# A change to a kernel

A Trainium2 kernel in raw Bass. Each change is traced through the code before it is run; then its result is given, and at the end why.

## The inputs

From the reference program:

~~~python
D_MODEL = 1024
BATCH = 1
SEQ = 256
DEPTH = 2
CTX_LEN = 256
GRID_W = 64
N_MIXERS = 2
N_HEADS = 16
N_KV_HEADS = 4
HEAD_DIM = D_MODEL // N_HEADS
KV_GROUP = N_HEADS // N_KV_HEADS
ROPE_PAIRS_PER_AXIS = HEAD_DIM // 4
ROPE_THETA = 10000.0
Q_BLOCK = 128
CONV_WIDTH = 31
CONV_PAD = CONV_WIDTH // 2
D_FF = (((8 * D_MODEL + 2) // 3 + 255) // 256) * 256
N_CONV_LAYERS = (DEPTH + N_MIXERS - 1) // N_MIXERS
N_ATTN_LAYERS = DEPTH // N_MIXERS
N_MOD = 6
EPS = 1e-6
HEAD_DIM_2 = 64
ROPE_DIMS = HEAD_DIM_2 // 4
ROPE_THETA_2 = 500000.0
CONV_W = 3
CONV_WIDTH_2 = 512
DIFF_HEADS = 4
DIFF_V_DIM = 2 * HEAD_DIM_2
NSA_HEADS = 8
NSA_GROUPS = 2
NSA_HPG = NSA_HEADS // NSA_GROUPS
CMP_BLOCK = 32
CMP_STRIDE = 16
SEL_BLOCK = 64
SEL_TOPK = 16
N_LOCAL_SEL = 2
WINDOW = 512
PHI_HIDDEN = 128
BRANCH_WIDTH = 512
N_BRANCHES = 3
D_FF_2 = 2816
ALPHA = (2 * DEPTH) ** 0.25
BETA = (8 * DEPTH) ** -0.25
LN_EPS = 1e-5
NEG = -1e30
BIG = 1e30
D_IN = sum(COL_SIZES)
def setup_inputs(seed=0):
    out = dict(first_inputs(seed))
    for name, value in second_inputs(seed + 1).items():
        if name != "x":
            out[name + "_2"] = value
    return out
def setup_inputs(seed=0):
    import zlib
    import numpy as np
    out = dict(_drawn_inputs(seed))
    spreads = {}
    factors = {'conv_b_pw1': 8.0,
     'conv_b_dw': 7.356,
     'conv_ln_b': 8.0,
     'conv_b_pw2': 6.771,
     'attn_q_g': 8.0,
     'attn_k_g': 8.0,
     'diff_subln_2': 8.0,
     'nsa_cmp_pos_2': 7.119,
     'ffn_conv_b_2': 6.073}
    for name, (base, spread) in spreads.items():
        noise = np.random.default_rng([zlib.crc32(name.encode()), seed]).standard_normal(out[name].shape)
        drawn = base * np.exp(spread * noise) if base else spread * noise
        out[name] = __import__('jax').numpy.asarray(drawn.astype(out[name].dtype))
    for name, factor in factors.items():
        out[name] = (out[name] * factor).astype(out[name].dtype)
    return out
~~~

## The kernel

This version passes the check below. Parts that the changes do not touch are left out, as marked.

~~~python
import numpy as np
from contextlib import ExitStack
import concourse.bass as bass
from concourse import mybir
F32 = mybir.dt.float32
F32R = mybir.dt.float32r
ACT = mybir.ActivationFunctionType
ALU = mybir.AluOpType
AX = mybir.AxisListType.X
D = 1024
T = 256
FT = 22
PIECE = 1024
NRAW = 7
# ... lines 15 to 21 left out
LAM_INIT = [0.8 - 0.6 * float(np.exp(-0.3 * l)) for l in range(2)]
CONVW = 31
PAD = 15
CONV_DVE = (0, 1, 2, 3)
CHUNK = 8
CHUNKS = [(i, min(CHUNK, CONVW - i)) for i in range(0, CONVW, CHUNK)]
# ... lines 28 to 38 stand in the diff
        for k in range(k0, k0 + kt):
            b.extend(("w", name, idx, k * 128, c0, 128, 128) for name, idx, c0 in tiles)
    def run(tiles, first, k0=0, kt=8, then=()):
        group(tiles[:first], k0, kt)
        mod(*then)
        for t in tiles[first:]:
            group([t], k0, kt)
    def cols(name, idx, c0, n, width):
# ... lines 47 to 53 stand in the diff
        for n in parts:
            run([(name, (l,), c0 + j * 128) for j in range(j0, j0 + n) for name, c0 in up], FIRST, then=() if j0 else then)
# ... lines 56 to 63 stand in the diff
    run([("attn_wk", (0,), m * 128) for m in range(2)], 2)
    cols("attn_wv", (0,), 0, 256, 256)
    mod("A")
    run([("attn_wq", (0,), m * 128) for m in range(8)], 1)
    mod("T0", "T1")
    run([("attn_wo", (0,), m * 128) for m in range(8)], FIRST)
    ffn(w13, "ffn_w2", 1, FFN1, ["G"])
    for l in range(2):
        def z(*tiles, first=1):
            run([("w_in_2", (l,), c0) for c0 in tiles], first)
        z(*[o + 128 * m for m in range(4) for o in (2048, 1536)], first=FIRST)
        cols("w_in_2", (l,), 2560, 512, 512)
        z(*[128 * m for m in (28, 29, 30, 32)])
        for kv in range(2):
            for k in range(16):
                b.append(("raw", "nsa_phi_w1_2", (l, kv), k * 128, 0, 128, 128))
# ... lines 80 to 84 left out
        for m in range(8):
            z(4376 + (16 + m) * 128)
            for br in range(3):
                group([("w_branch_2", (l, br), m * 128)], 0, 4)
        run([("w_o_2", (l,), m * 128) for m in range(8)], FIRST)
# ... lines 90 to 92 left out
    out, at = [], 0
# ... lines 94 to 100 left out
def vec_plan():
    off, at = {}, 0
    for name, n in (("c", 8), ("c_ctx", 8), ("b_mod", 96), ("norm_g", 64), ("conv_b_pw1", 16), ("conv_w_dw", 248),
# ... lines 104 to 115 left out
    off, at = {}, 0
# ... lines 117 to 126 left out
    def sig(self, name, *points):
        if name not in self.sems:
            self.sems[name] = self.make(name)
        self.value[name] = self.value.get(name, 0) + 1
        for p in points:
            assert not self.final or self.point[p] == (name, self.value[name]), p
            assert self.final or p not in self.point, p
            self.point[p] = (name, self.value[name])
        return self.sems[name]
    def on(self, *point):
        if not self.final:
            return None, 0
        name, v = self.point[point]
        return self.sems[name], v
# ... lines 141 to 145 left out
    def wait_ge(self, s, v):
        if s is not None and v > self.got.get(id(s), 0):
            self.e.wait_ge(s, v)
            self.got[id(s)] = v
# ... lines 150 to 157 left out
        self.ev, self.bufs, self.turn, self.held, self.until, self.before = ev, {}, {}, {}, {}, {}
# ... lines 159 to 180 left out
def build(nc, wstream, vecs_d, const_d, xin, out):
# ... lines 182 to 194 left out
    with ctx:
        def sb(name, shape, dt=F32):
            return ctx.enter_context(nc.sbuf_tensor(name, shape, dt))
        raw = sb("raw", [128, NRAW, PIECE])
# ... lines 199 to 206 left out
        MOD = sb("MOD", [128, 2, 48, 2])
        MA = sb("MA", [128, 2, 4, 2, 8])
# ... lines 209 to 227 left out
        sig, on, now = ev.sig, ev.on, ev.now
        s_raw = [ctx.enter_context(nc.semaphore(f"raw_landed{i}")) for i in range(NRAW)]
# ... lines 230 to 252 left out
        scratch(1, row=[0], sq=[1, 2, 3], acc=[4], t=[5, 6, 7], s=[8, 9, 10])
        scratch(2, hr=[1, 2, 3, 4, 7, 8], hq=[9, 10], wide=[5, 6])
        scratch(3, row=[0], p=[5, 6, 7, 8, 9, 10])
        scratch(4, row=[0], sq=[1, 2, 3], acc=[4], t=[5, 6, 7], s=[8, 9, 10])
# ... lines 257 to 268 left out
        def vec(name, i=0, n=1):
            return VEC[:, voff[name] + i:voff[name] + i + n]
        def mvec(l, which, s, k):
            return MOD[:, l, which * 8 + k, s:s + 1]
        def f32(ap):
            return ap.bitcast(F32)
        def H2(k):
# ... lines 276 to 297 left out
        cmp_v = MOD[0:15].rearrange("p a b c -> p (a b c)")[:, 0:128]
# ... lines 299 to 317 left out
        def sync(e):
            w = Seen(e)
            def load(dst, src, s):
                e.dma_start(dst, src).then_inc(s, 16)
            nv0, nc0 = voff["conv_b_pw1"], coff["ones"]
            load(VEC[:, 0:nv0], vecs_d[:, 0:nv0], s_vec)
            for p in range(npiece):
                if p >= NRAW:
                    if p - NRAW in israw:
# ... lines 327 to 337 stand in the diff
            for k in range(8):
                w.wait_ge(*on("x_out", k))
                load(out[k * 128:(k + 1) * 128, :], X[:, 0, k, :], s_out)
            e.wait_ge(s_out, 16 * 8)
        def tensor(e):
            w = Seen(e)
            queue = {raw_: [b for b in blocks if (b[4] == "raw") == raw_] for raw_ in (False, True)}
# ... lines 345 to 347 left out
            def block(kind):
                raw_ = kind == "raw"
                p, o, width, last, got = queue[raw_][at[raw_]]
                at[raw_] += 1
                assert got == kind, (got, kind, at)
                return p, o, last
            def bank(ring, key, *until):
# ... lines 355 to 361 stand in the diff
                        p, o, last = block("w")
                        hi, lo = (x[:, turn_of[p] % NPIECE, o:o + 128] for x in (whi, wlo))
                        turn_tag.setdefault(turn_of[p], key[0])
                        for key_ in keys:
                            tile_turn[key_] = turn_of[p]
                        xh, xl = src(k)
                        dst = got[ti][:, 0:n]
                        w.wait_ge(*on("lo", p))
                        for point in xon(k):
                            w.wait_ge(*on(*point))
                        e.matmul(dst, hi, xh, start=k == 0, stop=False)
                        e.matmul(dst, hi, xl, start=False, stop=False)
                        i = e.matmul(dst, lo, xh, start=False, stop=k == kt - 1)
# ... lines 375 to 382 stand in the diff
                got = [bank("pm", ("lin", key, s), *until(s)) for s in range(tiles)]
                for k in range(8):
                    p, o, last = block(kind)
                    hi, lo = (x[:, turn_of[p] % NPIECE, o:o + n] for x in (whi, wlo))
                    turn_tag.setdefault(turn_of[p], key)
# ... lines 388 to 390 left out
                    for point in xon(k):
                        w.wait_ge(*on(*point))
                    for s in range(tiles):
                        xa, xb = xh[:, s * 128:(s + 1) * 128], xl[:, s * 128:(s + 1) * 128]
                        e.matmul(got[s][:, 0:n], xa, hi, start=k == 0, stop=False)
                        e.matmul(got[s][:, 0:n], xb, hi, start=False, stop=False)
                        i = e.matmul(got[s][:, 0:n], xa, lo, start=False, stop=k == 7)
                        points = ([("wdone", p)] if last and s == tiles - 1 else []) + ([("lin", key, s)] if k == 7 else [])
# ... lines 399 to 408 stand in the diff
                    pieces.append(block("raw")[0])
                    block("raw")
                w.wait_ge(*landed(pieces[0]))
                w.wait_ge(*landed(pieces[1]))
                o = 2 * (MOST - 1 - m)
                last = m == n - 1 and half == 1
                for c in range(4):
                    p = pieces[c // 2]
                    i = e.matmul(dst[32 * c:32 * c + 32, :], csz[:, 4 * half + c, o:o + 32],
                                 raw[:, p % NRAW, (c % 2) * 512:(c % 2 + 1) * 512], start=m == half == 0, stop=last)
# ... lines 419 to 423 left out
            def feed(*names):
                pend.extend((name, m, half) for name in names for m in range(MODS[name][1]) for half in range(2))
            def bite(n):
                for name, m, half in pend[:n]:
                    mod_half(name, m, half)
                del pend[:n]
            def mod_tr(ring="pm"):
                for name in ends[:1]:
                    n = MODS[name][1]
                    t = slots.at(("row", name))
                    b = bank(ring, ("modtr", name), ("mods", name))
                    w.wait_ge(*con_in)
                    w.wait_ge(*on("row", name))
                    for j in range(4):
                        i = e.matmul(b[:, 2 * n * j:2 * n * (j + 1)], t[:, j * 128:(j + 1) * 128], con("blocks", 0, 2 * n),
                                     start=True, stop=True)
                    i.then_inc(sig("pe_mod", ("modtr", name)), 1)
                del ends[:1]
# ... lines 442 to 453 left out
            def acc_sums(S, n):
                bank("pst", ("stat", S), ("root", S))
# ... lines 456 to 460 left out
            def widen(S, n, *until, ring="pt", r=None):
                b = bank(ring, ("spread", S), *until)
                r = slots.at(("root", S))[:, 0:n // 4] if r is None else r
                w.wait_ge(*on("rec", S))
                for c in range(4):
                    i = e.matmul(b[:, c * n // 4:(c + 1) * n // 4], con("quad", c, c + 1).broadcast_to((128, 128)), r,
                                 start=True, stop=True)
                i.then_inc(sig("pe_stat", ("spread", S)), 1)
            def spread(S, n, until, root=None):
                b = bank("pt", ("spread", S), *until)
                col = slots.at(("root", S)) if root is None else root
                w.wait_ge(*on("rec", S))
                for c in range(n // 128):
                    i = e.matmul(b[:, c * 128:(c + 1) * 128], col[:, c:c + 1].broadcast_to((128, 128)), con("ident"),
                                 start=True, stop=True)
                i.then_inc(sig("pe_stat", ("spread", S)), 1)
            def residual(R, S, n):
                widen(S, n, ("rdone", R, 7))
            def x_sums(R, n):
                bank("pst", ("stat", R), ("root", R))
                for k in range(8):
                    w.wait_ge(*on("sq", R, k))
                    quarters(R, slots.at(("sq", R, k)), n, k == 0, k == 7, ("sums", R) if k == 7 else ("xsum", R, k))
                    bite(1)
# ... lines 485 to 498 stand in the diff
            def norm_sums(k, first, last):
                w.wait_ge(*on("fin", k))
                quarters("cz", Y[:, k * 512:(k + 1) * 512], 512, first, last, ("zsum", k))
                w.wait_ge(*on("sq", "cv", k))
                quarters("cv", slots.at(("sq", "cv", k)), 512, first, last, ("sums", "cv") if last else ("xsum", "cv", k))
# ... lines 504 to 506 left out
            for i_ in range(CONVW + 1):
                c, q = i_ // CHUNK, i_ % CHUNK
                w.wait_ge(*on("dg", c))
                if i_ == CONVW:
                    w.wait_ge(*on("shift"))
                dg = DG[:, c % 3, :, :, :]
                for ct in range(4):
                    for r in range(4):
                        rows = slice(32 * r, 32 * r + 32)
                        src = U[rows, 4 + ct, :, i_:i_ + T] if i_ < CONVW else two(slots.at("shift")[rows, :])
# ... lines 517 to 521 left out
                if i_ % 3 == 2 and i_ < 30:
                    bite(1)
                    if i_ == 29:
                        mod_tr("mods")
# ... lines 526 to 531 left out
                if i_ == 13:
                    w.wait_ge(*on("root", "cs"))
                    widen("cs", 512, ("shift",), ring="norm")
# ... lines 535 to 539 left out
            feed("N")
            norm_sums(2, False, False)
            norm_sums(3, False, False)
            bite(1)
            for k in range(4, 8):
                norm_sums(k, False, k == 7)
            bite(1)
# ... lines 547 to 550 left out
            bite(2)
            lin([("pw2", m) for m in range(FIRST)], 8, H2, 512, hx("cn"))
            mod_tr("pst")
            for m in range(FIRST, 8):
                lin([("pw2", m)], 8, H2, 512, hx("cn"))
            acc_sums("y0", 512)
            feed("F")
            bite(1)
# ... lines 559 to 561 left out
            def ffn(l, parts, n, S, Yk):
                src = H2 if n == 512 else H1
                j0 = 0
                for pi, cnt in enumerate(parts):
                    ups = [("up", l, j0 + j, s) for j in range(cnt) for s in range(2)]
                    lin(ups[:FIRST], 8, src, n, hx(S))
                    for u in ups[FIRST:]:
                        lin([u], 8, src, n, hx(S))
                    singles([("down", l, pi, m) for m in range(8)], FIRST, cnt, lambda k: hid(l, k, n), n,
# ... lines 571 to 574 left out
            feed("A")
            bite(1)
# ... lines 577 to 690 left out
            for l in range(2):
                DQ, DK, DV, NQ, KD, VD, YCh, YCl = MIX[l]
                xon = (lambda k: [("xp", k)]) if l == 0 else (lambda k: [("lnl", 0, 2, k)])
# ... lines 694 to 891 left out
                def centered(F, keys, kt, src, xo):
                    b = bank("pt", ("cq", l, F), ("cvar", l, F))
                    def squares(ms, first=False, last=False):
                        for m in ms:
                            t = slots.at(("csq", l, F, m))
                            w.wait_ge(*on("csq", l, F, m))
                            for c in range(2):
                                i_ = e.matmul(b[:, c:c + 1], t[:, c * 128:(c + 1) * 128], con("mean", 0, 1),
                                              start=first and m == 4 and c == 0, stop=last and m == 7 and c == 1)
                            i_.then_inc(sig("pe_stat", ("csum", l, F, m)), 1)
                    lin(keys[:4], kt, src, T, xo)
                    lin([keys[4]], kt, src, T, xo)
                    s = bank("pst", ("mean4", l, F), ("less4", l, F))
# ... lines 905 to 907 left out
                    lin([keys[5]], kt, src, T, xo)
                    lin([keys[6]], kt, src, T, xo)
                    squares((4, 0, 5, 1, 2), first=True)
                    lin([keys[7]], kt, src, T, xo)
# ... lines 912 to 922 left out
                for pi, cnt in enumerate(FFN1):
                    ups = [("up2", l, j0 + j, s) for j in range(cnt) for s in range(2)]
                    singles(ups, FIRST, 8, XS, T, lambda k: [("lnl", l, 1, k)])
# ... lines 926 to 928 left out
                    if pi == 0:
                        singles(keys, FIRST, cnt, src, T, xo)
# ... lines 931 to 934 left out
        def scalar(e):
# ... lines 936 to 938 left out
            def hi_to(key, ahead=None):
                for s in range(nxt[0], reach(key, ahead) + 1):
                    p = split_of[s]
                    w.wait_ge(*landed(p))
                    if s >= NPIECE:
                        w.wait_ge(*on("wdone", split_of[s - NPIECE]))
                    e.activation(whi[:, s % NPIECE, :], raw[:, p % NRAW, :], ACT.Copy).then_inc(sig("act_hi", ("hi", p)), 1)
                    nxt[0] = s + 1
            def buf(stage, ring, key, *until):
                for u in slots.take(stage, ring, key, *until):
# ... lines 949 to 953 left out
            def row(stage, name):
                t = buf(stage, "row", ("row", name), ("modtr", name))
                w.wait_ge(*on("modmm", name))
                e.activation(t, slots.at(("mod", name)), ACT.Copy).then_inc(sig("act_mod", ("row", name)), 1)
            def root(S, cols, until, eps="eps6"):
                t = buf(0, "root", ("root", S), until)
# ... lines 960 to 974 left out
                e.activation(shape(t), src, ACT.Square).then_inc(sig("act_sq", ("sq", S, k)), 1)
            def x_square(R, k, n):
                t = buf(1 if n == 512 else 4, "sq", ("sq", R, k), ("sums", R) if k == 7 else ("xsum", R, k))
                w.wait_ge(*on("x", R, k))
                src = X[:, 0:2, k, :] if n == 512 else X[:, 0, k, :]
# ... lines 980 to 987 stand in the diff
                                     bias=mvec(l, shift, s, k))
                i.then_inc(sig("act_x", ("xh", S, k)), 1)
            w.wait_ge(*vec_in)
            w.wait_ge(*on("zero"))
            e.activation(csz[:, :, 2 * MOST - 2:2 * MOST], vec("c", 0, 16).rearrange("p (s k) -> p k s", s=2), ACT.Silu).then_inc(
                sig("act_mod", ("sil",)), 1)
            preload(ACT.Sqrt)
            w.wait_ge(*x_in)
            for k in range(8):
# ... lines 997 to 1008 stand in the diff
                t = buf(1, "s", ("sg", j), ("ev", "pw1", 2 * j + 1))
                w.wait_ge(*on("lin", "pw1", 2 * j))
                e.activation(t, slots.at(("lin", "pw1", 2 * j)), ACT.Sigmoid, bias=vec("conv_b_pw1", 8 + j)).then_inc(
                    sig("act_ev", ("ev", "pw1", 2 * j)), 1)
                hi_to(("pw1", 2 * j + 1))
# ... lines 1014 to 1022 left out
            t = buf(1, "s", "shift", ("conv", 3), ("fin", 3))
            w.wait_ge(*on("spread", "cs"))
            e.activation(t, slots.at(("spread", "cs")), ACT.Copy).then_inc(sig("act_ev", ("shift",)), 1)
            conv_square(0)
            conv_square(1)
            hi_to(("pw1", 15), 1)
            row(1, "C")
            hi_to(("pw1", 15), 4)
# ... lines 1031 to 1038 left out
            for k in range(8):
                t = slots.at(("ct", k))
                w.wait_ge(*on("ct", k))
                e.activation(t, t, ACT.Silu, bias=vec("conv_ln_b", k), scale=vec("conv_ln_g", k)).then_inc(
                    sig("act_x", ("csl", k)), 1)
                w.wait_ge(*on("csl", k))
                e.activation(H2(k)[0], t, ACT.Copy).then_inc(sig("act_x", ("xh", "cn", k)), 1)
                if k == 1:
                    row(1, "N")
            for m in range(8):
# ... lines 1049 to 1053 left out
                e.activation(y, slots.at(("lin", "pw2", m)), ACT.Identity, bias=vec("conv_b_pw2", m)).then_inc(
# ... lines 1055 to 1057 left out
            def residual(R, S, n, name):
                root4(S, n)
                for k in range(8):
                    x_square(R, k, n)
                    if k == 5:
                        row(1 if n == 512 else 4, name)
                root4(R, n)
            residual("r0", "y0", 512, "F")
            preload(ACT.Silu)
            for k in range(8):
                modulated("n1", 0, 3, 2, k)
# ... lines 1069 to 1191 left out
            for l in range(2):
# ... lines 1193 to 1249 left out
                for n in range(11):
                    if n < 8:
                        nk = 128 * (n % 2 + 1)
                        p, sm = slots.at(("dp", l, n)), slots.at(("dsm", l, n))
                        for m in range(2):
                            w.wait_ge(*on("dneg", l, n, m))
                            pm = p[:, m * 256:m * 256 + nk]
# ... lines 1257 to 1278 left out
                    if 0 <= n - 2 < 8 and n % 2:
                        h = (n - 2) // 2
                        w.wait_ge(*on("dsum", l, h))
                        e.activation(dvar[:, 2 * h:2 * h + 2], slots.at(("dst", l, h))[:, 0:2], ACT.Copy).then_inc(
# ... lines 1283 to 1398 left out
                def centered(F, keys, then):
# ... lines 1400 to 1420 left out
                    for k in range(8):
                        t = slots.at(("lnt", l, F, k))
                        w.wait_ge(*on("lnt", l, F, k))
                        if l == 1 and F == 2:
                            e.activation(X[:, 0, k, :], t[:, 0:T], ACT.Identity, bias=vec(b, l * 8 + k)).then_inc(
                                sig("act_x", ("x_out", k), ("lnh", l, F, k)), 1)
                        else:
                            e.activation(XS(k)[0], t[:, 0:T], ACT.Identity, bias=vec(b, l * 8 + k)).then_inc(
# ... lines 1429 to 1431 left out
                for pi, cnt in enumerate(FFN1):
# ... lines 1433 to 1442 left out
                    for j in range(j0, j0 + cnt):
                        t = buf(st + 4, "cv", ("cv", l, j), ("fl", l, j))
                        for s in range(2):
# ... lines 1446 to 1449 left out
                            e.activation(t[:, s * T:(s + 1) * T], slots.at(("lin",) + key)[:, 0:T], ACT.Identity,
                                         scale=vec("ffn_conv_w_2", l * 132 + 88 + c), bias=vec("ffn_conv_b_2", l * 44 + c)).then_inc(
# ... lines 1452 to 1468 left out
        def vector(e):
            w = Seen(e)
            nxt = [0]
            def lo_to(key, ahead=None):
                for s in range(nxt[0], reach(key, ahead) + 1):
                    nxt[0] = s + 1
                    if on_pool(s):
                        continue
                    p = split_of[s]
                    i = s % NPIECE
                    w.wait_ge(*on("hi", p))
                    e.tensor_tensor(wlo[:, i, :], raw[:, p % NRAW, :], f32(whi[:, i, :]), ALU.subtract).then_inc(
                        sig("dve_lo", ("lo", p)), 1)
            def buf(stage, ring, key, *until):
                for u in slots.take(stage, ring, key, *until):
# ... lines 1484 to 1489 left out
            def acc_add(S, k, n):
# ... lines 1491 to 1495 left out
                e.tensor_tensor(acc, acc, slots.at(("sq", S, k))[:, 0:n], ALU.add).then_inc(sig("dve_acc", *points), 1)
            def rec(S, cols):
                t = slots.at(("root", S))[:, 0:cols]
                w.wait_ge(*on("root", S))
                e.reciprocal(t, t).then_inc(sig("dve_rec", ("rec", S)), 1)
            def rec4(S, n):
                t = slots.at(("root", S))[:, 0:n // 4]
# ... lines 1503 to 1527 stand in the diff
                    for s in range(segs):
                        c = slice(k * 512 + s * T, k * 512 + (s + 1) * T)
                        i = e.scalar_tensor_tensor(out=Hl[:, c], in0=t[:, s * T:(s + 1) * T], scalar=mvec(l, shift, s, k),
                                                   in1=f32(Hh[:, c]), op0=ALU.add, op1=ALU.subtract)
                    i.then_inc(sig("dve_x", ("xl", S, k)), 1)
# ... lines 1533 to 1538 stand in the diff
                        i = e.scalar_tensor_tensor(out=t[:, s * T:(s + 1) * T], in0=X[:, s, k, :], scalar=MA[:, l, slot, s, k:k + 1],
                                                   in1=r[:, s * T:(s + 1) * T], op0=ALU.mult, op1=ALU.mult)
# ... lines 1541 to 1548 stand in the diff
                n = segs * T
                stage = 1 if segs == 2 else 4
                r = slots.at(("spread", S))
                rec4(S, n)
                w.wait_ge(*on("ma", l, slot))
                def add(k):
                    t = slots.at(("rt", R, k))
                    xs = X[:, 0:2, k, :] if segs == 2 else X[:, 0, k, :]
                    w.wait_ge(*on("rt", R, k))
                    e.tensor_tensor(xs, xs, two(t) if segs == 2 else t[:, 0:T], ALU.add).then_inc(sig("dve_x", ("x", R, k)), 1)
                def low(k):
                    w.wait_ge(*on("xph", k))
                    e.tensor_tensor(XS(k)[1], X[:, 0, k, :], f32(XS(k)[0]), ALU.subtract).then_inc(sig("dve_x", ("xp", k)), 1)
                for k in range(8):
                    t = buf(stage, "t", ("rt", R, k), ("x", R, k))
                    w.wait_ge(*on("spread", S))
                    for s in range(segs):
                        i = e.scalar_tensor_tensor(out=t[:, s * T:(s + 1) * T], in0=Y[:, k * 512 + s * T:k * 512 + (s + 1) * T],
                                                   scalar=MA[:, l, slot, s, k:k + 1], in1=r[:, s * T:(s + 1) * T],
                                                   op0=ALU.mult, op1=ALU.mult)
                    i.then_inc(sig("dve_x", ("rt", R, k), *([("rdone", R, 7)] if k == 7 else [])), 1)
                    if pool:
                        if k % 2:
                            add(k - 1)
                    else:
                        if k:
                            add(k - 1)
                        if k > 1:
                            low(k - 2)
                if pool:
                    rec4(R, n)
                else:
                    add(7)
                    low(6)
                    low(7)
# ... lines 1584 to 1594 stand in the diff
            def tap(n=1):
                for k, i in taps[:n]:
                    y = two(Y[:, k * 512:(k + 1) * 512])
                    u = U[:, k, :, i:i + T]
                    wt = vec("conv_w_dw", i * 8 + k)
                    points = [("tap", k, i)] + ([("cv", k)] if i == CONVW - 1 else [])
                    if i == 0:
                        w.wait_ge(*on("u", k))
                        c = e.tensor_scalar(y, u, wt, vec("conv_b_dw", k), ALU.mult, ALU.add)
                    else:
                        w.wait_ge(*on("tap", k, i - 1))
                        c = e.scalar_tensor_tensor(out=y, in0=u, scalar=wt, in1=y, op0=ALU.mult, op1=ALU.add)
                    c.then_inc(sig("dve_conv", *points), 1)
                del taps[:n]
            for j in range(8):
                lo_to(("pw1", 2 * j))
# ... lines 1611 to 1613 left out
                w.wait_ge(*on("ev", "pw1", 2 * j))
                w.wait_ge(*on("lin", "pw1", 2 * j + 1))
                e.scalar_tensor_tensor(out=U[:, j, :, PAD:PAD + T], in0=two(slots.at(("lin", "pw1", 2 * j + 1))),
                                       scalar=vec("conv_b_pw1", j), in1=two(t), op0=ALU.add, op1=ALU.mult).then_inc(
                    sig("dve_u", ("u", j), ("ev", "pw1", 2 * j + 1)), 1)
                lo_to(("pw1", 2 * j + 1))
                if j >= 2:
                    tap(5)
            def shift(k):
                y = Y[:, k * 512:(k + 1) * 512]
                w.wait_ge(*on("shift"))
                w.wait_ge(*on("cv", k))
                e.tensor_tensor(y, y, slots.at("shift"), ALU.subtract).then_inc(sig("dve_y", ("fin", k)), 1)
            tap(32)
            shift(0)
            shift(1)
            tap(len(taps))
            shift(2)
            shift(3)
            lo_to(("pw1", 15), 2)
            mod_add("C")
            for r in range(4):
                w.wait_ge(*on("conv", r))
                e.tensor_scalar(Y[:, (4 + r) * 512:(5 + r) * 512], slots.at(("conv", r)), vec("conv_b_dw", 4 + r), None,
                                ALU.add).then_inc(sig("dve_y", ("fin", 4 + r)), 1)
            mod_scale(0, 1, 2, 1, 0.0)
            lo_to(("pw1", 15), 4)
# ... lines 1641 to 1649 left out
            def conv_lo(k):
                w.wait_ge(*on("xh", "cn", k))
                e.tensor_tensor(H2(k)[1], slots.at(("ct", k)), f32(H2(k)[0]), ALU.subtract).then_inc(sig("dve_x", ("xl", "cn", k)), 1)
# ... lines 1653 to 1665 left out
            for m in range(8):
# ... lines 1667 to 1669 left out
                if m == 5:
                    mod_add("N")
                    mod_scale(0, 2, 4, 2, 1.0)
            residual("r0", "y0", 0, 1, 2)
            mod_add("F")
            modulated("n1", "r0", 0, 2, 3, 2)
            def ffn(l, parts, n, Yk):
                j0 = 0
                for pi, cnt in enumerate(parts):
                    def low(j):
                        hi, lo = hid(l, j - j0, n)
                        w.wait_ge(*on("hidh", l, j))
                        e.tensor_tensor(lo, slots.at(("fs", l, j))[:, 0:n], f32(hi), ALU.subtract).then_inc(
                            sig("dve_hid", ("hidl", l, j)), 1)
# ... lines 1684 to 1689 left out
                        e.tensor_tensor(t, slots.at(("lin", "up", l, j, 1))[:, 0:n], t, ALU.mult).then_inc(
                            sig("dve_hid", ("fm", l, j), ("ev", "up", l, j, 1)), 1)
# ... lines 1692 to 1695 left out
                    for m in range(8):
                        lo_to(("down", l, pi, m))
                        if pi:
# ... lines 1699 to 1701 left out
                            e.tensor_tensor(y, slots.at(("lin", "down", l, pi, m))[:, 0:n], y, ALU.add).then_inc(
# ... lines 1703 to 1728 left out
            def rope(key, dst, src, cs, sn, done):
# ... lines 1730 to 1732 left out
                e.tensor_tensor(dst, src, con(cs), ALU.mult).then_inc(sig("dve_rope", ("rcos", key)), 1)
                w.wait_ge(*on("rcos", key))
                e.tensor_tensor(dst, dst, t, ALU.add).then_inc(sig("dve_rope", done), 1)
# ... lines 1736 to 1776 left out
            def lam_end(l):
# ... lines 1778 to 1783 left out
                e.tensor_scalar(SM[:, o + 7:o + 8], SM[:, o + 6:o + 7], LAM_INIT[l], None, ALU.add).then_inc(
# ... lines 1785 to 1827 left out
            for l in range(2):
# ... lines 1829 to 1845 left out
                def compress(kv, src):
# ... lines 1847 to 1857 left out
                    e.tensor_tensor(kb3, kb3, pos, ALU.add).then_inc(sig("dve_cmp", ("kbp", l, kv)), 1)
# ... lines 1859 to 1868 left out
                def early(i):
                    what = EARLY[i]
                    if what[0] == "values":
                        key = f"val{l}"
                        lo_to((key,))
                        for s in range(2):
                            w.wait_ge(*on("vda", l, s))
                            e.tensor_scalar(gate3[:, s, :], gate3[:, s, :], 0.5, 0.5, ALU.mult, ALU.add).then_inc(
# ... lines 1877 to 1884 left out
                def masked(b, n, qt, p, mx, mask_point, neg_point):
                    mask = con("causal", 128, 256) if qt == 0 else con("causal")
                    e.tensor_tensor_reduce(p, b, mask, 1.0, 0.0, ALU.add, ALU.max, mx[:, 0:1]).then_inc(
# ... lines 1888 to 1914 left out
                def ya(j):
# ... lines 1916 to 1922 left out
                    e.tensor_tensor(a, slots.at(("lin", "ya", l, j, 1))[:, 0:T], a, ALU.mult).then_inc(
                        sig("dve_ya", ("ev", "ya", l, j, 1)), 1)
# ... lines 1925 to 1927 left out
                    e.scalar_tensor_tensor(out=c[:, 1:T], in0=a[:, 0:T - 1], scalar=wt[1], in1=c[:, 1:T], op0=ALU.mult,
                                           op1=ALU.add).then_inc(sig("dve_ya"), 1)
                    w.wait_ge(*now("dve_ya"))
                    e.scalar_tensor_tensor(out=c[:, 2:T], in0=a[:, 0:T - 2], scalar=wt[0], in1=c[:, 2:T], op0=ALU.mult,
                                           op1=ALU.add).then_inc(sig("dve_ya"), 1)
# ... lines 1933 to 1935 left out
                    e.tensor_tensor(a, slots.at(("lin", "ya", l, j, 2))[:, 0:T], c, ALU.mult).then_inc(
                        sig("dve_ya", ("ev", "ya", l, j, 2)), 1)
# ... lines 1938 to 1946 left out
                def c_first(qt):
# ... lines 1948 to 1951 left out
                    for par in range(2):
                        e.tensor_tensor(s3[:, par:8:2, :], slots.at(("cs", l, qt, par))[:, 0:60].rearrange("p (h n) -> p h n", h=4),
                                        con("cmpadd", qt * 15, qt * 15 + 15).rearrange("p (o n) -> p o n", o=1).broadcast_to((128, 4, 15)),
                                        ALU.add).then_inc(sig("dve_cmp", ("cadd", l, qt, par)), 1)
# ... lines 1956 to 1960 left out
                def c_second(qt):
# ... lines 1962 to 1965 left out
                    e.tensor_reduce(rr[:, 8:16], s3, AX, ALU.add).then_inc(sig("dve_cmp"), 1)
# ... lines 1967 to 2042 left out
                for m in range(8):
# ... lines 2044 to 2046 left out
                    for br in range(3):
# ... lines 2048 to 2059 left out
                        e.scalar_tensor_tensor(out=t2 if br else mg, in0=gt, scalar=1.0, in1=slots.at(("lin",) + key)[:, 0:T],
                                               op0=ALU.add, op1=ALU.mult).then_inc(sig("dve_y", ("ev",) + key), 1)
                        if br:
                            w.wait_ge(*on("ev", *key))
                            e.tensor_tensor(mg, mg, t2, ALU.add).then_inc(sig("dve_y", ("mgadd" if br == 1 else "mg", l, m)), 1)
# ... lines 2065 to 2068 left out
                def centered(F, keys, then):
# ... lines 2070 to 2075 left out
                    def tile(m):
                        w.wait_ge(*on("lin", *keys[m]))
                        w.wait_ge(*on("pre", l, F, m))
                        e.tensor_tensor(ysl(m), slots.at(("lin",) + keys[m])[:, 0:T], ysl(m), ALU.add).then_inc(
# ... lines 2080 to 2120 left out
                    e.tensor_tensor(ds, ds, ysl(7), ALU.add).then_inc(sig("dve_y", ("ldsum", l, F)), 1)
# ... lines 2122 to 2138 left out
                    def low(k):
                        w.wait_ge(*on("lnh", l, F, k))
                        e.scalar_tensor_tensor(out=XS(k)[1], in0=slots.at(("lnt", l, F, k))[:, 0:T], scalar=vec(bn, l * 8 + k),
                                               in1=f32(XS(k)[0]), op0=ALU.add, op1=ALU.subtract).then_inc(
                            sig("dve_x", ("lnl", l, F, k)), 1)
# ... lines 2144 to 2160 left out
                for pi, cnt in enumerate(FFN1):
# ... lines 2162 to 2166 left out
                    def low(j):
                        w.wait_ge(*on("fh", l, j))
                        e.tensor_tensor(FH[l][1][:, j - j0, :], slots.at(("cv", l, j))[:, T:2 * T], f32(FH[l][0][:, j - j0, :]),
                                        ALU.subtract).then_inc(sig("dve_hid", ("fl", l, j)), 1)
                    for j in range(j0, j0 + cnt):
                        t = slots.at(("cv", l, j))
                        for s in range(2):
# ... lines 2174 to 2179 left out
                            e.scalar_tensor_tensor(out=cv[:, 1:T], in0=bk[:, 0:T - 1], scalar=vec("ffn_conv_w_2", c + 44),
                                                   in1=cv[:, 1:T], op0=ALU.mult, op1=ALU.add).then_inc(sig("dve_hid", ("cv1", l, j, s)), 1)
                            w.wait_ge(*on("cv1", l, j, s))
                            e.scalar_tensor_tensor(out=cv[:, 2:T], in0=bk[:, 0:T - 2], scalar=vec("ffn_conv_w_2", c),
                                                   in1=cv[:, 2:T], op0=ALU.mult, op1=ALU.add).then_inc(
# ... lines 2185 to 2194 left out
                    if pi == 0:
                        for m in range(8):
                            lo_to(keys[m])
                            w.wait_ge(*on("lin", *keys[m]))
                            e.scalar_tensor_tensor(out=Y[:, m * T:(m + 1) * T], in0=X[:, 0, m, :], scalar=ALPHA,
                                                   in1=slots.at(("lin",) + keys[m])[:, 0:T], op0=ALU.mult, op1=ALU.add).then_inc(
# ... lines 2201 to 2205 left out
        def gpsimd(e):
            w = Seen(e)
            nxt = [0]
            def lo_to(key, ahead=None):
                for s in range(nxt[0], reach(key, ahead) + 1):
                    nxt[0] = s + 1
                    if not on_pool(s):
                        continue
                    p = split_of[s]
                    i = s % NPIECE
                    w.wait_ge(*on("hi", p))
                    e.tensor_tensor(wlo[:, i, :], raw[:, p % NRAW, :], f32(whi[:, i, :]), ALU.subtract).then_inc(
                        sig("pool_lo", ("lo", p)), 1)
            def residual(R, segs):
                for k in (1, 3, 5, 7):
                    t = slots.at(("rt", R, k))
                    xs = X[:, 0:2, k, :] if segs == 2 else X[:, 0, k, :]
                    w.wait_ge(*on("rt", R, k))
                    e.tensor_tensor(xs, xs, two(t) if segs == 2 else t[:, 0:T], ALU.add).then_inc(sig("pool_x", ("x", R, k)), 1)
# ... lines 2225 to 2255 left out
            for l in range(2):
                st = 10 + 10 * l
                lo_to(("mb", l, 7, 2), 0)
                def centered(F, keys):
# ... lines 2260 to 2268 left out
                    e.tensor_tensor(ds, ysl(4), ysl(5), ALU.add).then_inc(sig("pool_ds", ("ds5", l, F)), 1)
                    w.wait_ge(*on("ds5", l, F))
                    w.wait_ge(*on("cent", l, F, 6))
                    e.tensor_tensor(ds, ds, ysl(6), ALU.add).then_inc(sig("pool_ds", ("ds6", l, F)), 1)
# ... lines 2273 to 2276 left out
                    for k in range(8):
                        w.wait_ge(*on("lnt", l, F, k))
                        e.tensor_tensor(X[:, 0, k, :], slots.at(("lnt", l, F, k))[:, 0:T],
                                        vec(b, l * 8 + k).broadcast_to((128, T)), ALU.add).then_inc(
# ... lines 2281 to 2376 left out
def stream_array(a):
    plan, total = stream_plan()
    w = np.zeros((total // PIECE, 128, PIECE), np.float32)
    for at, (kind, name, idx, r0, c0, n, width) in plan:
        dst = w[at // PIECE, :, at % PIECE:at % PIECE + n]
        src = np.asarray(a[name])[idx]
# ... lines 2383 to 2411 left out
~~~

## The check

Each version is built for the chip and then run in the instruction-level simulator with its race detector on. The run must end, and the outputs must be finite and agree with the reference within bounds. A version can fail by a data race, a semaphore race, a deadlock, NaN or inf, wrong values, a read of memory that it has not written, or a refusal by the build. The simulator fills memory that was never written with NaN and refuses most reads of bytes that still belong to an earlier tile.

## Change 1, to the kernel above

~~~diff
--- before.py
+++ after.py
@@ -28,11 +28,14 @@
 FFN0 = [8, 7, 7]
 FFN1 = [11, 11]
 FIRST = 4
-MODS = {"S": (0, 4), "C": (4, 4), "N": (8, 2), "F": (10, 3), "A": (13, 3), "T0": (16, 4), "T1": (20, 2),
-        "G": (22, 2)}
+MODS = {"S0": (0, 2, 2), "S1": (1, 2, 2), "C": (4, 4, 1), "N": (8, 2, 1), "F": (10, 3, 1), "A": (13, 3, 1),
+        "T0": (16, 4, 1), "T1": (20, 2, 1), "G": (22, 2, 1)}
 MOST = 4
 EARLY = [("kc",), ("vc",), ("kdup", 0), ("kdup", 1), ("hidden",), ("values",), ("nq", 0), ("nq", 1), ("nq", 2), ("nq", 3)]
 LATE = [("ya", j) for j in range(4)] + [("gate", m) for m in range(16)]
+def mod_groups(name):
+    g0, n, by = MODS[name]
+    return range(g0, g0 + n * by, by)
 def stream_blocks():
     b = []
     def group(tiles, k0=0, kt=8):
@@ -47,7 +50,7 @@
         b.extend(("w", name, idx, k * 128, c0, n, width) for k in range(8))
     def mod(*names):
         for name in names:
-            for g in range(MODS[name][0], sum(MODS[name])):
+            for g in mod_groups(name):
                 b.extend(("raw", "w_mod", (g // 12,), k * 128, g % 12 * 512, 512, 512) for k in range(8))
     def ffn(up, down, l, parts, then=()):
         j0 = 0
@@ -56,8 +59,13 @@
             run([(down, (l,), m * 128) for m in range(8)], FIRST, j0, n)
             j0 += n
     w13 = (("ffn_w1", 0), ("ffn_w3", 0))
-    mod("S")
-    run([("conv_w_pw1", (0,), (o + j) * 128) for j in range(8) for o in (8, 0)], FIRST)
+    pw1 = [("conv_w_pw1", (0,), (o + j) * 128) for j in range(8) for o in (8, 0)]
+    mod("S0")
+    group(pw1[:FIRST], 0, 4)
+    mod("S1")
+    group(pw1[:FIRST], 4, 4)
+    for t in pw1[FIRST:]:
+        group([t])
     mod("C")
     run([("conv_w_pw2", (0,), m * 128) for m in range(8)], FIRST, then=["N"])
     ffn(w13, "ffn_w2", 0, FFN0, ["F"])
@@ -327,11 +335,11 @@
                         w.wait_ge(*on("wdone", p - NRAW))
                     else:
                         w.wait_ge(*on("lo", p - NRAW))
-                load(raw[:, p % NRAW, :], wstream[p], s_raw[p % NRAW])
-                if p == 2:
+                if p == 1:
                     load(CON[:, 0:nc0], const_d[:, 0:nc0], s_con)
                     for seg in range(2):
                         load(X[:, seg, :, :], xin[seg], s_x)
+                load(raw[:, p % NRAW, :], wstream[p], s_raw[p % NRAW])
                 if p == 20:
                     load(CON[:, nc0:], const_d[:, nc0:], s_rest)
                     load(VEC[:, nv0:], vecs_d[:, nv0:], s_rest)
@@ -355,7 +363,7 @@
                 for u in slots.take(part[0], ring, key, *until):
                     w.wait_ge(*u)
                 return slots.at(key)
-            def lin(keys, kt, src, n, xon, until=None):
+            def lin(keys, kt, src, n, xon, until=None, between=lambda k: None):
                 got = [bank("pm", ("lin",) + key, *(until(key) if until else [("ev",) + key])) for key in keys]
                 for k in range(kt):
                     for ti, key in enumerate(keys):
@@ -375,8 +383,9 @@
                         points = ([("wdone", p)] if last else []) + ([("lin",) + key] if k == kt - 1 else [])
                         if points:
                             i.then_inc(sig("pe_lin", *points), 1)
-            def singles(keys, first, *a, **k):
-                lin(keys[:first], *a, **k)
+                    between(k)
+            def singles(keys, first, *a, between=lambda k: None, **k):
+                lin(keys[:first], *a, between=between, **k)
                 for key in keys[first:]:
                     lin([key], *a, **k)
             def lin_tok(key, kind, n, tiles, src, xon, until):
@@ -399,10 +408,10 @@
                         if points:
                             i.then_inc(sig("pe_lin", *points), 1)
             def mod_half(name, m, half):
-                first, n = MODS[name]
+                n = MODS[name][1]
                 if m == half == 0:
                     w.wait_ge(*on("sil"))
-                    bank("pst" if name[0] == "T" else "pm", ("mod", name), ("row", name))
+                    bank("pst" if name[0] == "T" or name == "S1" else "pm", ("mod", name), ("row", name))
                 dst = slots.at(("mod", name))
                 pieces = []
                 for q in range(2):
@@ -485,14 +494,18 @@
                 mod_tr()
             def hx(S):
                 return lambda k: [("xh", S, k), ("xl", S, k)]
-            feed("S")
-            bite(4)
+            feed("S0", "S1")
+            bite(3)
             acc_sums("x0", 512)
-            bite(2)
+            bite(1)
+            mod_tr()
             widen("x0", 512, ("mt", "n0", 7))
-            bite(2)
-            mod_tr()
-            singles([("pw1", 2 * j + s) for j in range(8) for s in range(2)], FIRST, 8, H2, 512, hx("n0"))
+            def second(k):
+                if k < 4:
+                    bite(1)
+                if k == 3:
+                    mod_tr()
+            singles([("pw1", 2 * j + s) for j in range(8) for s in range(2)], FIRST, 8, H2, 512, hx("n0"), between=second)
             feed("C")
             part[0] = -1
             got = [bank("conv", ("conv", r), ("fin", 4 + r)) for r in range(4)]
@@ -980,8 +993,7 @@
                 e.activation(two(t) if n == 512 else t[:, 0:T], src, ACT.Square).then_inc(sig("act_sq", ("sq", R, k)), 1)
             def modulated(S, l, shift, segs, k):
                 t = slots.at(("mt", S, k))
-                w.wait_ge(*on("mod", l, 2 * shift))
-                w.wait_ge(*on("mod", l, 2 * shift + 1))
+                w.wait_ge(*on("mod", l, 2 * shift + k // 4))
                 w.wait_ge(*on("mt", S, k))
                 for s in range(segs):
                     i = e.activation(Hh[:, k * 512 + s * T:k * 512 + (s + 1) * T], t[:, s * T:(s + 1) * T], ACT.Identity,
@@ -997,12 +1009,17 @@
                 acc_square(1, "x0", k, X[:, 0:2, k, :], two)
             root4("x0", 512)
             preload(ACT.Sigmoid)
-            row(1, "S")
+            row(1, "S0")
             hi_to(("pw1", 0), -3)
             for k in range(8):
                 modulated("n0", 0, 0, 2, k)
-                if k < 4:
-                    hi_to(("pw1", 0), k - 2)
+                if k == 0:
+                    hi_to(("pw1", 0), -2)
+                if k == 3:
+                    row(1, "S1")
+                    hi_to(("pw1", 0), -1)
+                if k == 4:
+                    hi_to(("pw1", 0), 0)
             w.wait_ge(*rest_in)
             for j in range(8):
                 hi_to(("pw1", 2 * j))
@@ -1503,25 +1520,27 @@
                 w.wait_ge(*on("root", S))
                 e.reciprocal(t, t).then_inc(sig("dve_rec", ("rec", S)), 1)
             def mod_add(name):
-                g0, n = MODS[name]
+                g0, n, by = MODS[name]
                 new = slots.at(("modtr", name))[:, 0:8 * n].rearrange("p (j g s) -> p j g s", j=4, g=n)
-                bm = vec("b_mod", 4 * g0, 4 * n).rearrange("p (g j o) -> p j g o", g=n, o=1).broadcast_to((128, 4, n, 2))
-                dst = MOD[:, :, :, :].rearrange("p l a s -> p (l a) s")[:, 4 * g0:4 * (g0 + n), :]
+                at = slice(g0, g0 + (n - 1) * by + 1, by)
+                bm = vec("b_mod", 0, 96).rearrange("p (g j o) -> p j g o", j=4, o=1)[:, :, at, :].broadcast_to((128, 4, n, 2))
+                dst = MOD[:, :, :, :].rearrange("p l a s -> p (l a) s").rearrange("p (g j) s -> p j g s", j=4)[:, :, at, :]
                 w.wait_ge(*vec_in)
                 w.wait_ge(*on("modtr", name))
-                e.tensor_tensor(dst.rearrange("p (g j) s -> p j g s", g=n), new, bm, ALU.add).then_inc(
-                    sig("dve_mod", ("mods", name), *[("mod", g // 12, g % 12) for g in range(g0, g0 + n)]), 1)
-            def mod_scale(l, slot, which, gi, plus):
-                w.wait_ge(*on("mod", l, 2 * which))
-                w.wait_ge(*on("mod", l, 2 * which + 1))
+                e.tensor_tensor(dst, new, bm, ALU.add).then_inc(
+                    sig("dve_mod", ("mods", name), *[("mod", g // 12, g % 12) for g in mod_groups(name)]), 1)
+            def mod_scale(l, slot, which, gi, plus, k0=0, k1=8):
+                for g in range(k0 // 4, k1 // 4):
+                    w.wait_ge(*on("mod", l, 2 * which + g))
                 for s in range(2):
-                    i = e.scalar_tensor_tensor(out=MA[:, l, slot, s, :], in0=MOD[:, l, which * 8:which * 8 + 8, s], scalar=plus,
-                                               in1=vec("norm_g", (l * 4 + gi) * 8, 8), op0=ALU.add, op1=ALU.mult)
-                i.then_inc(sig("dve_mod", ("ma", l, slot)), 1)
+                    i = e.scalar_tensor_tensor(out=MA[:, l, slot, s, k0:k1], in0=MOD[:, l, which * 8 + k0:which * 8 + k1, s],
+                                               scalar=plus, in1=vec("norm_g", (l * 4 + gi) * 8 + k0, k1 - k0), op0=ALU.add,
+                                               op1=ALU.mult)
+                i.then_inc(sig("dve_mod", ("ma", l, slot, k0), *([("ma", l, slot)] if k1 == 8 else [])), 1)
             def modulated(S, R, l, slot, shift, segs, meanwhile=lambda k: None):
                 stage = 1 if segs == 2 else 4
                 r = slots.at(("spread", R))
-                w.wait_ge(*on("ma", l, slot))
+                w.wait_ge(*on("ma", l, slot, 0))
                 def low(k):
                     t = slots.at(("mt", S, k))
                     w.wait_ge(*on("xh", S, k))
@@ -1533,6 +1552,8 @@
                 for k in range(8):
                     t = buf(stage, "t", ("mt", S, k), ("xl", S, k))
                     w.wait_ge(*on("spread", R))
+                    if k == 4:
+                        w.wait_ge(*on("ma", l, slot))
                     if R != "x0":
                         w.wait_ge(*on("x", R, k))
                     for s in range(segs):
@@ -1541,8 +1562,10 @@
                     i.then_inc(sig("dve_x", ("mt", S, k)), 1)
                     if k == 0:
                         low(0)
-                    if k > 1:
+                    if k > 1 and (k != 4 or R != "x0"):
                         low(k - 1)
+                    if k == 3 and R == "x0":
+                        low(3)
                     meanwhile(k)
                 low(7)
             def residual(R, S, l, slot, segs, pool=True):
@@ -1584,11 +1607,18 @@
             for k in range(1, 7):
                 acc_add("x0", k, 512)
             rec4("x0", 512)
-            mod_add("S")
-            mod_scale(0, 0, 1, 0, 1.0)
+            mod_add("S0")
+            mod_scale(0, 0, 1, 0, 1.0, 0, 4)
             w.wait_ge(*x_in)
-            lo_to(("pw1", 0), -3)
-            modulated("n0", "x0", 0, 0, 0, 2, lambda k: lo_to(("pw1", 0), k - 2) if k < 4 else None)
+            def first_norm(k):
+                if k in (0, 2):
+                    lo_to(("pw1", 0), k // 2 - 3)
+                if k == 3:
+                    mod_add("S1")
+                    mod_scale(0, 0, 1, 0, 1.0, 4, 8)
+                if k in (4, 6):
+                    lo_to(("pw1", 0), k // 2 - 3)
+            modulated("n0", "x0", 0, 0, 0, 2, first_norm)
             w.wait_ge(*rest_in)
             w.wait_ge(*on("pad"))
             taps = [(k, i) for pair in (CONV_DVE[c:c + 2] for c in range(0, len(CONV_DVE), 2)) for i in range(CONVW) for k in pair]
~~~

### Trace

1. The hunks, in order:
- `MODS`: S splits into S0 (groups 0, 2) and S1 (groups 1, 3), each entry gaining a step; `mod_groups` is added.
- The stream: 16 raw blocks, 16 pw1 blocks (k 0..3), 16 raw blocks, 16 pw1 blocks (k 4..7), then the single tiles.
- Sync: CON and X loads move ahead of raw piece 1.
- PE `lin` and `singles` gain `between`; `mod_half` puts S1 in ring `pst`; the opening bites are reordered.
- ACT: `modulated` waits for one group per k; `row` is issued twice; `hi_to` calls move.
- DVE: `mod_add` is strided, `mod_scale` takes k0 and k1, and `modulated` and its callback are reordered.

2. Does PE consume blocks in stream order? A raw group is 8*512 = 4096 columns, four pieces. S0 is pieces 0..7, the first pw1 half is 16*128 = 2048 columns, pieces 8 and 9, S1 is pieces 10..17, and the second pw1 half is pieces 18 and 19. `lin` runs k outer, tile inner, as `group(pw1[:FIRST], 0, 4)` does, so k=0,1 use piece 8, k=2,3 piece 9, k=4,5 piece 18 and k=6,7 piece 19. Raw and weight blocks have separate queues. Each half uses two pieces: S1's four halves follow k=0..3 with 10-11, 12-13, 14-15, 16-17. The remaining groups of one tile are eight blocks, one piece each. The counts match.

3. Can a load block its own consumer? Load p waits for p-7. Load 15 waits for `lo` of 8, load 16 for `lo` of 9, load 17 for raw piece 10, load 18 for 11 and load 19 for 12. Piece 8 loads after piece 1 is used, and piece 9 after piece 2. PE uses those in its first bites, before any weight is needed. Pieces 16-17 are needed after k=3, so piece 9 must be split without S1. ACT splits turn 1 after k=0 and DVE subtracts at k=2; neither needs S1.

4. ACT and DVE around the first half. The stream's last piece of pw1 tile 0 is turn 3, so offsets -3, -2, -1, 0 mean turns 0..3, subject to the omitted `reach`. DVE k=0 writes mt0, does `low(0)` after xh0, then turn 0. k=1 writes mt1. k=2 writes mt2, does `low(1)`, then turn 1. k=3 needs a `t` slot: three slots, the tenant mt0 is released by xl0, already issued. It then does `low(2)` and the added `low(3)`, which waits for ACT's xh3. ACT produces xh3 before `row(1, "S1")`. So PE gets xl3 before DVE blocks in `mod_add("S1")`.

5. Is the circle through S1 closed? PE runs k=3, the last half, then `mod_tr`, which waits for `row` S1. ACT's row waits for `modmm` S1, which PE issued before. DVE waits for `modtr` S1. Each waits only for earlier instructions. ACT next splits turn 2: piece 18 needs raw 11, already consumed. DVE k=4 skips its low, since xl3 was signed already; mt4 needs xl1. Its turn 2 subtraction waits for `hi` 18, issued by ACT before xh4. k=5 does `low(4)`; k=6 does `low(5)`, then turn 3, whose `hi` ACT issues right after xh4; k=7 does `low(6)`, and the tail `low(7)`. Each low occurs once, so no point is signed twice.

6. Some turns can be on Pool. Those are excluded from DVE by `on_pool(s)`, and Pool's printed `lo_to` waits only for `hi`; its opening calls are left out, and the diff does not alter them. Nothing printed gives Pool a wait on S1.

7. PSUM. S1's accumulator takes `pst` at k=0; its earlier tenant is the x0 statistic, released by `root` x0, which precedes the `rec` that `widen` waited for. The four lin banks stay open. The Trainium skill's PSUM page says a starting matmul clears bits only in its own bank and the quadrants written, so a separate bank leaves the pw1 sums intact. `start=m == half == 0` opens each 32-row quadrant once, and S1 continues with m=0 half 1, then m=1.

8. Does `modtr` S1 find a bank in `pm`? The sequence is mod S0, modtr S0, four lins, modtr S1. Five must be live at once. With six banks it reuses mod S0's, free after row S0; with five it reuses modtr S0's, free after `mods`. With four it would wait for `ev` of an open lin and hang. The bank table is left out. Apart from `pst` and `pt`, one bank each would leave six of eight; the printed lines show no shortage.

9. Row buffer. Ring `row` has slot 0; row S1 waits for `modtr` S0, issued by PE before widen. All 128 rows of the mod bank are written by four 32-row outputs, so the full copy reads nothing unwritten.

10. `mod_add` arithmetic. S0 gives `at` = 0:3:2, groups 0 and 2; S1 gives 1:4:2, groups 1 and 3. `b_mod` becomes j=4, g=24, sliced to [128, 4, 2, 1] and broadcast over s. MOD becomes 96 columns by s, then [128, 4, 24, 2], sliced to [128, 4, 2, 2]. `new` is 8*2 = 16 columns of the same shape, group order 0,2 matching m=0,1 and stream order. For by=1, C gives 4:8, as before. One operand is PSUM and the others are SBUF, legal for VectorE, with three free dimensions as before.

11. Which halves are read? Group 0 holds shift k 0..3, group 2 scale k 0..3. `mod_scale(..., 0, 4)` waits for group 2; ACT k=0..3 wait for group 0. The second call waits for group 3 and writes MA columns 4..7; DVE waits for `("ma", 0, 0)` at k=4, and ACT k=4 waits for group 1. Full calls sign `("ma", l, slot, 0)` and `("ma", l, slot)` together, so other norms and residuals find theirs. The s=0 operation has no own increment, as before, and the increment rides on the later s=1; ACT/DVE queues are strict FIFO.

12. Same-memory overlap: S1's MOD write touches groups 1 and 3, while ACT's earlier reads touch group 0 and come before row S1 anyway. MA's second half is disjoint from DVE reads of the first.

13. Sync move: X and CON use `s_x` and `s_con`, with consumers' waits kept, and at p=1 the load waits on nothing. Bias and `vec_in` are unaffected.

14. Weighed up: no printed line gives a certain fault. The riskiest access is modtr S1 in `pm` amid four open sums, resting on the omitted bank table; the stall risk at pieces 15 and 16 closes by the turn 0 and 1 splits and by `low(3)` before `mod_add("S1")`. The forecast is a pass.

Verdict before the run: it passes the check (chance of passing: 83 in 100).

### Result

The version passed the check. It also gave the right result on a Trainium2 chip.

## Why change 1 passed

A near version failed with a data race:

~~~text
RaceCondition: Single-core race (core 0)
READ(MA) without proper synchronization with prior op WRITE(MA) which is DVE instruction #30, but this READ is only synchronized with DVE instructions through #29.
Prior Instruction I-4668 : DVE TensorScalarPtr wait:S[dve_mod]>=3 out=[dt.float32@MA_set+4:[[128, 128], [1, 4]]] in=[dt.float32@MOD_set+24:[[192, 128], [2, 4]], 1, dt.float32@VEC_set+116:[[1500, 128], [1, 4]]] op0=AluOpType.add reverse0=False op1=AluOpType.mult reverse1=False apply_transpose=False is_tensor_scalar_addr=False is_scalar_tensor_tensor=True is_tensor_tensor_scan=False negate_second_output=False 
[cut]
~~~

From that version to this one:

~~~diff
--- before.py
+++ after.py
@@ -1553,4 +1553,6 @@
                     t = buf(stage, "t", ("mt", S, k), ("xl", S, k))
                     w.wait_ge(*on("spread", R))
+                    if k == 4:
+                        w.wait_ge(*on("ma", l, slot))
                     if R != "x0":
                         w.wait_ge(*on("x", R, k))
~~~

The easiest place to break is DVE reading its own fresh result. `mod_scale(0, 0, 1, 0, 1.0, 4, 8)` now runs inside `modulated`, after k=3. At k=4 the same engine takes `MA[:, l, slot, s, k:k + 1]` as a scalar. The opening wait, `on("ma", l, slot, 0)`, stands for the first half only.

By the code, `dve_mod` reaches 1 with `mod_add("S0")`, 2 with the first scale, 3 with `mod_add("S1")` and 4 with the second scale. `if k == 4: w.wait_ge(*on("ma", l, slot))` therefore waits for 4.

Without it the near version raced. Its prior write, `MA_set+4` with four columns and a wait on `dve_mod` >= 3, is the s=0 operation of the second scale. The cut message does not show the reader; it is likely the k=4, s=0 multiply.

The deciding rule comes from the message and the Trainium skill's VectorE page: DVE program order does not make a same-engine read after write safe. That page also measured one intervening DVE op as removing the stale read. Here the s=1 scale stands between the s=0 write and its likely reader, so harm by the near version on a chip is not run.

`low(3)` before `mod_add("S1")` separately keeps PE's k=3 from waiting on a DVE that waits for S1.

The trace in hindsight. The forecast was right. Step 11 decided it: it has the second call write MA columns 4..7 and DVE wait for `("ma", 0, 0)` at k=4, the very line the near version lacked. Steps 3 to 5 close the circle through S1 with correct piece numbers and slot releases. Step 8 rested on the left-out bank table, and steps 4 and 6 on the omitted `reach` and Pool's opening calls; the pass settles that these cause no stall or conflict in this version. Step 14 called the S1 transpose bank the riskiest access, while the near run points to the MA read.

To carry over. When a small DVE result is split into halves and the second is produced in the middle of a loop on that engine, check that a wait that covers the second half's writes, or an explicit drain, comes before the first iteration reading that half, since the wait before the loop covers only the first.
